# A change to a kernel

A Trainium2 kernel in Tile for eight cores. Each change is traced through the code before it is run; then its result is given, and at the end why.

## The inputs

From the reference program:

~~~python
D_MODEL = 1024
BATCH = 1
SEQ = 256
DEPTH = 2
GRID_W = 64
NA_HEADS = 4
NA_HEAD_DIM = 64
NA_KH = 8
NA_KW = 16
NA_QB = 16
MLA_HEADS = 4
MLA_Q_LORA = 256
MLA_KV_LORA = 128
MLA_NOPE = 64
MLA_ROPE = 32
MLA_V = 64
GQA_HEADS = 8
GQA_KV_HEADS = 2
GQA_HEAD_DIM = 64
N_BRANCHES = 3
FFN_HIDDEN = -(-8 * D_MODEL // (3 * 256)) * 256
Q_BLOCK = 128
ROPE_THETA = 10000.0
AXIAL_THETA = 10000.0
NORM_EPS = 1e-6
N_MOD = 6
kernel_name = "hybrid_na_mla_gqa_encoder"
_drawn_inputs = setup_float32
def setup_float32(seed: int = 0) -> dict:
    key = jax.random.key(0)
    ks = jax.random.split(key, 24)
    f32 = jnp.float32
    def w(k, shape, fan_in):
        return jax.random.normal(k, shape, f32) * fan_in ** -0.5
    def gain(k, shape):
        return 1.0 + 0.02 * jax.random.normal(k, shape, f32)
    L, D = DEPTH, D_MODEL
    return {
        "x": jax.random.normal(ks[0], (BATCH, SEQ, D), f32),
        "c": jax.random.normal(ks[1], (BATCH, D), f32),
        "ada_w": w(ks[2], (L, D, N_MOD * D), D),
        "ada_b": 0.02 * jax.random.normal(ks[3], (L, N_MOD * D), f32),
        "norm_mix_g": gain(ks[4], (L, D)),
        "norm_ffn_g": gain(ks[5], (L, D)),
        "w_in": w(ks[6], (L, D, _in_cols()), D),
        "na_rpb": 0.1 * jax.random.normal(ks[7], (L, NA_HEADS, 2 * NA_KH - 1, 2 * NA_KW - 1), f32),
        "mla_q_norm_g": gain(ks[8], (L, MLA_Q_LORA)),
        "mla_kv_norm_g": gain(ks[9], (L, MLA_KV_LORA)),
        "mla_w_uq": w(ks[10], (L, MLA_Q_LORA, MLA_HEADS * (MLA_NOPE + MLA_ROPE)), MLA_Q_LORA),
        "mla_w_ukv": w(ks[11], (L, MLA_KV_LORA, MLA_HEADS * (MLA_NOPE + MLA_V)), MLA_KV_LORA),
        "gqa_q_norm_g": gain(ks[12], (L, GQA_HEAD_DIM)),
        "gqa_k_norm_g": gain(ks[13], (L, GQA_HEAD_DIM)),
        "w_br_na": w(ks[14], (L, NA_HEADS * NA_HEAD_DIM, D), NA_HEADS * NA_HEAD_DIM),
        "w_br_mla": w(ks[15], (L, MLA_HEADS * MLA_V, D), MLA_HEADS * MLA_V),
        "w_br_gqa": w(ks[16], (L, GQA_HEADS * GQA_HEAD_DIM, D), GQA_HEADS * GQA_HEAD_DIM),
        "w_out": w(ks[17], (L, D, D), D),
        "ffn_w_gate_up": w(ks[18], (L, D, 2 * FFN_HIDDEN), D),
        "ffn_w_down": w(ks[19], (L, FFN_HIDDEN, D), FFN_HIDDEN),
        "final_norm_g": gain(ks[20], (D,)),
    }
def setup_float32(seed=0):
    import zlib
    import numpy as np
    out = dict(_drawn_inputs(seed))
    spreads = {}
    factors = {'norm_mix_g': 6.47,
     'norm_ffn_g': 3.02,
     'na_rpb': 4.574,
     'mla_q_norm_g': 8.0,
     'mla_kv_norm_g': 8.0,
     'gqa_q_norm_g': 8.0,
     'gqa_k_norm_g': 8.0,
     'final_norm_g': 2.969}
    for name, (base, spread) in spreads.items():
        noise = np.random.default_rng([zlib.crc32(name.encode()), seed]).standard_normal(out[name].shape)
        drawn = base * np.exp(spread * noise) if base else spread * noise
        out[name] = __import__('jax').numpy.asarray(drawn.astype(out[name].dtype))
    for name, factor in factors.items():
        out[name] = (out[name] * factor).astype(out[name].dtype)
    return out
def setup_inputs():
    return {k: jnp.asarray(v).astype(jnp.bfloat16) for k, v in setup_float32(0).items()}
~~~

## The kernel

This version passes the check below. Parts that the changes do not touch are left out, as marked.

~~~python
import numpy as np
import ml_dtypes
from concourse import mybir
import concourse.bass as bass
BF = mybir.dt.bfloat16
F16 = mybir.dt.float16
F32 = mybir.dt.float32
ACT = mybir.ActivationFunctionType
ALU = mybir.AluOpType
AX = mybir.AxisListType
ALL8 = ("core_a", "core_b", "hbm")
L, S, D = 2, 256, 1024
FH = 352
EPS = 1e-6
C_F, C_KR, C_KG, C_KN, C_QG, C_QN, C_VG, C_VN = 0, 48, 80, 144, 208, 336, 400, 464
WCOLS = 528
XS = 1.0 / 16
def input_shard_spec():
    return {
        "c": (None, ALL8),
        "ada_w": (None, ALL8, None),
        "w_br_na": (None, None, ALL8),
        "w_br_mla": (None, None, ALL8),
        "w_br_gqa": (None, None, ALL8),
        "w_out": (None, None, ALL8),
        "ffn_w_down": (None, None, ALL8),
    }
def _tables():
# ... lines 29 to 33 left out
    def group(pos):
        ang = (pos[:, None].astype(np.float32) * inv[None, :].astype(np.float32)).astype(np.float64)
        c, s = np.cos(ang), np.sin(ang)
        return np.concatenate([c, c], 1), np.concatenate([-s, s], 1)
# ... lines 38 to 60 left out
    m = np.tile(vflip, (2, 4)).astype(np.float32)
# ... lines 62 to 70 left out
def kernel(tc, ins, outs):
    nc = tc.nc
    ins = {k: v if isinstance(v, bass.AP) else v[:] for k, v in ins.items()}
    pe, dve, act, pool_e, sp = nc.tensor, nc.vector, nc.scalar, nc.gpsimd, nc.sync
# ... lines 75 to 80 left out
    with contextlib.ExitStack() as es:
        cp = es.enter_context(tc.sbuf_pool(name="cp", bufs=1))
        wk = es.enter_context(tc.sbuf_pool(name="wk", bufs=1))
        pp = es.enter_context(tc.psum_pool(name="pp", bufs=1))
        ET = mybir.EngineType
        es.enter_context(tc.manual_schedule(engines={ET.Activation, ET.PE, ET.DVE, ET.Pool, ET.SP}))
        def bank(i, shape, dt=F32, name="bk"):
            return pp.tile(shape, dt, name=name, tag=f"b{i}")
        def dma(out, in_, eng=None):
            in_ = in_ if isinstance(in_, bass.AP) else in_[:]
            (eng or sp).dma_start(out=out, in_=in_)
        def tables(name):
            act.preload_act_table_set(name)
        SILU, LNEXP = "silu_and_others", "natural_log_exp_and_others"
        xn = cp.tile([128, 2, D], BF, name="xn")
        tables(LNEXP)
        dma(xn[:, 0], ins["x"][0][0:128, :], act)
        HC = (118, 117, 117)
        ccol = cp.tile([128, 1], BF, name="ccol")
        dma(ccol[:], ins["c"].rearrange("o d -> d o"))
        ij = cp.tile([128, 2, 128], BF, name="ij")
        dma(ij[:], ij_d[:])
        adap = []
        def load_ada(l, q):
            adap.append(cp.tile([128, 2048], BF, name=f"ada{l}{q}", tag="adap", bufs=5))
            n = 1024 if l + q == 0 else 512
            for o in range(0, 2048, n):
                dma(adap[-1][:, o:o + n], ins["ada_w"][l][:, 2048 * q + o:2048 * q + o + n])
# ... lines 109 to 115 left out
        vec = cp.tile([128, 2, 128], BF, name="vec")
# ... lines 117 to 137 left out
        gr = cp.tile([1, 2, L, 64], BF, name="gr")
        dma(gr[:, 0], ins["gqa_q_norm_g"].unsqueeze(0), pool_e)
        dma(gr[:, 1], ins["gqa_k_norm_g"].unsqueeze(0), pool_e)
        for o_, i_ in vecs:
            dma(o_, i_, pool_e)
        ones = cp.tile([128, 512], BF, name="ones")
        dve.memset(ones[:], 1.0)
        nones = cp.tile([1, 128], BF, name="nones")
        dve.memset(nones[:], -1.0)
        ones32 = cp.tile([128, 128], F32, name="ones32")
        dve.memset(ones32[:], 1.0)
        epst = cp.tile([128, 2], F32, name="epst")
        dve.memset(epst[:, 0:1], EPS)
        dve.memset(epst[:, 1:2], EPS * XS * XS)
        def warm(n, b=7):
            ps = bank(b, [128, 512])
            for _ in range(n):
                pe.matmul(ps[:], lhsT=ones[:, 0:128], rhs=ones[:], start=True, stop=True)
        warm(9)
        ppid = pe.partition_id()
# ... lines 158 to 162 left out
        def load_attn(l, qs, part=("f", "k", "q"), eng=None, hk=hk):
            W = ins["w_in"][l].rearrange("(k p) f -> p k f", p=128)
            if wq[l] is None:
                wq[l] = cp.tile([128, 8, WCOLS], BF, name=f"wq{l}")
# ... lines 167 to 182 left out
        def load_v(l):
            W = ins["w_in"][l].rearrange("(k p) f -> p k f", p=128)
            t2 = ins["w_in"][l][:, 1696:1952].rearrange("(k p) (t f) -> p k t f", p=128, t=2)
            w = wq[l]
            for q in range(1 + l):
                ks = slice(4 * q, 4 * q + 4) if l else slice(0, 8)
                dma(w[:, ks, C_VG:C_VG + 64], t2[:, ks, 1, bass.ds(hk * 64, 64)])
                dma(w[:, ks, C_VN:C_VN + 64], W[:, ks, bass.ds(h * 64 + 512, 64)])
        def load_small(l, eng=None, h=h, hh=hh):
            rb[l] = cp.tile([128, 4, 64], BF, name=f"rb{l}")
            rp = ins["na_rpb"]
            for i in range(2):
                src = bass.AP(rp.tensor, l * 1860 + (5 - i) * 31 - 48,
                              [[465, 4], [62, 2], [1, 64], [31, 4], [1, 64]])
                dma(rb[l][64 * i:64 * i + 64],
                    src[bass.ds(h, 1), bass.ds(hh, 1)].rearrange("a b p r c -> (a b p) r c"), eng)
        def load_lat(l, h=h, eng=None):
            wukv[l] = cp.tile([128, 128], BF, name=f"wukv{l}")
            dma(wukv[l][:], ins["mla_w_ukv"][l][:, bass.ds(h * 128, 128)], eng)
            wuq[l] = cp.tile([128, 2, 96], BF, name=f"wuq{l}")
            wu = ins["mla_w_uq"][l].rearrange("(r a p) f -> a r p f", a=2, p=16)
            for a in range(2):
                dma(wuq[l][:, a], wu[a][:, :, bass.ds(h * 96, 96)], eng)
        def load_gate(l, bs=range(3)):
            if wgt[l] is None:
                wgt[l] = cp.tile([128, 8, 3, 128], BF, name=f"wgt{l}", tag="wgt")
            W = ins["w_in"][l].rearrange("(k p) f -> p k f", p=128)
            for b in bs:
                for q in range(2):
                    ks = slice(4 * q, 4 * q + 4)
                    dma(wgt[l][:, ks, b], W[:, ks, bass.ds(spid * 128 + (1952 + 1024 * b), 128)])
        def load_out(l):
            wbn[l] = cp.tile([128, 4, 128], BF, name=f"wbn{l}")
            dma(wbn[l][0:64], ins["w_br_na"][l].rearrange("(h p) f -> p h f", p=64))
            dma(wbn[l][64:128], ins["w_br_mla"][l].rearrange("(h p) f -> p h f", p=64))
            wbg[l] = cp.tile([128, 4, 128], BF, name=f"wbg{l}")
            wg_ = ins["w_br_gqa"][l].rearrange("(h p) f -> p h f", p=128)
            for q in range(2):
                dma(wbg[l][:, 2 * q:2 * q + 2], wg_[:, 2 * q:2 * q + 2])
            wo[l] = cp.tile([128, 8, 128], BF, name=f"wo{l}")
            w_ = ins["w_out"][l].rearrange("(k p) f -> p k f", p=128)
            for q in range(4):
                dma(wo[l][:, 2 * q:2 * q + 2], w_[:, 2 * q:2 * q + 2])
        def load_gu(l, qs):
            if wgu[l] is None:
                wgu[l] = cp.tile([128, 8, 2, FH], BF, name=f"wgu{l}", tag="wgu")
            W = ins["ffn_w_gate_up"][l].rearrange("(k p) f -> p k f", p=128)
            for gq in qs:
                g, q = gq // 4, gq % 4
                ks = slice(2 * q, 2 * q + 2)
                dma(wgu[l][:, ks, g], W[:, ks, bass.ds(spid * FH + 2816 * g, FH)])
        def load_down(l, qs=(0, 1, 2, 3, None), eng=None):
            if wdn[l] is None:
                wdn[l] = cp.tile([128, 8, 3, 128], BF, name=f"wdn{l}", tag="big3")
            wd = ins["ffn_w_down"][l].rearrange("(r q) f -> r q f", r=8)
            for q in qs:
                if q is None:
                    dma(wdn[l][117:118, :, 0], wd[:, 351:352].rearrange("r n f -> n r f"), eng)
                    continue
                rs_ = slice(2 * q, 2 * q + 2)
                dma(wdn[l][0:117, rs_].rearrange("p r c f -> p r (c f)"),
                    wd[rs_, 0:351].rearrange("r (n c) f -> n r (c f)", c=3), eng)
        nat = cp.tile([128, 2, 160], F32, name="nat")
# ... lines 246 to 249 left out
        load_v(0)
        qpid = pool_e.partition_id()
        q_h = pool_e.snap(qpid // 2)
        q_half = pool_e.snap(qpid % 2)
        q_hh = pool_e.snap(1 - q_half)
        load_lat(0)
        trt = cp.tile([128, 128], F32, name="trt")
        dma(trt[64:128, :], tr_d[bass.ds(half, 1)].rearrange("o p c -> (o p) c"))
        dve.memset(trt[0:64, :], 1.0)
        holds = cp.tile([1, 16], F16, name="holds")
        holds32 = cp.tile([1, 16], F32, name="holds32")
        hold_i = iter(range(16))
        def hold(t):
            i = next(hold_i)
            dma(holds[:, i:i + 1] if t.dtype == F16 else holds32[:, i:i + 1], t)
        load_gate(0, range(1))
        def pair(nm, shape, dt=F16):
            return [cp.tile(shape, dt, name=f"{nm}{l}") for l in range(L)]
        XW = 264
        mod0a = cp.tile([128, 9, 16], F32, name="mod0a")
        mod0b = cp.tile([128, 8, 32], F32, name="mod0b")
        mod1a = cp.tile([128, 8, 16], F32, name="mod1a")
        mod1b = cp.tile([128, 8, 32], F32, name="mod1b")
        both = lambda nm, shape: [cp.tile(shape, F16, name=nm)] * L
        fk = cp.tile([128, 256], F32, name="fk")
        fq = cp.tile([128, 2, 256], F32, name="fq")
# ... lines 276 to 279 left out
        h1 = [cp.tile([128, 8, (XW, 256)[u]], F16, name=f"h1{u}") for u in range(2)]
        sall = [cp.tile([8, 256], F32, name=f"sall{i}") for i in range(3)]
        stok = cp.tile([128, 8, 2], F32, name="stok")
        fin = cp.tile([128, 8, 2, 128], F16, name="fin")
        xo = cp.tile([128, 2, 128], BF, name="xo")
        shared = [mod0a, mod0b, mod1a, mod1b, fk, fq, oall[0], mall[0], xall[0]] + [a[0] for a in aall] + h1 + sall + [stok, fin]
        NS = 27
# ... lines 287 to 289 left out
        def gather(dst, src, pat="R p f -> S p R f"):
            s = cc.sems[next(sem_i)]
            inc = cc.remote_dma_broadcast_einops(dst, src, remote_sem=s, repeat=pat)
            cc.wait_inc(s, inc, acquire=[dst])
        def gather_f(src):
            s = cc.sems[next(sem_i)]
            pat = "R p f -> S (R p) f"
            inc = cc.remote_dma_broadcast_einops(fk[:], src[32:48], remote_sem=s, repeat=pat)
            cc.wait_inc(s, inc, acquire=[fk[:]])
            s = cc.sems[next(sem_i)]
            inc = 0
            for a in range(2):
                inc += cc.remote_dma_broadcast_einops(fq[:, a], src[16 * a:16 * a + 16], remote_sem=s, repeat=pat)
            cc.wait_inc(s, inc, acquire=[fq[:]])
        def bc(ap_, shape):
            return ap_.broadcast_to(shape)
        def stt(out, in0, scalar, in1, op0, op1, eng=None, **kw):
            (eng or dve).scalar_tensor_tensor(out, in0, scalar, in1, op0, op1, **kw)
        flat = lambda a: a.rearrange("p a b -> p (a b)")
        sc = cp.tile([128, 4], F32, name="sc")
        dve.tensor_scalar(sc[:, 0:1], ccol[:], -80.0, None, ALU.max)
        act.activation(sc[:, 1:2], sc[:, 0:1], ACT.Exp, scale=-1.0)
        dve.tensor_scalar(sc[:, 2:3], sc[:, 1:2], 1.0, None, ALU.add)
        dve.reciprocal(sc[:, 2:3], sc[:, 2:3])
        dve.tensor_tensor(sc[:, 3:4], sc[:, 2:3], ccol[:], ALU.mult)
        cs = cp.tile([128, 2], BF, name="cs")
# ... lines 316 to 318 left out
        id32 = cp.tile([128, 128], F32, name="id32")
        dve.tensor_copy(id32[:], ident)
        def mod_mm(ws, b, js=None, ps=None):
            n = 16 * len(ws)
            if ps is None:
                ps = bank(b, [128, n, 2])
            for j in js or range(n):
                pe.matmul(ps[:, j], lhsT=ws[j // 16][:, 128 * (j % 16):128 * (j % 16) + 128], rhs=cs[:],
                          start=True, stop=True)
            return ps
        def mod_send(ps, n, dst):
            m = wk.tile([128, n], F32, name=f"mp{n}")
            dve.tensor_reduce(out=m[:], in_=ps[:], axis=AX.X, op=ALU.add)
            gather(dst if isinstance(dst, bass.AP) else dst[:], m[:])
        mods = pair("mods", [128, 48], F32)
        def mod_sum(src, l, o, n):
            r_ = wk.tile([128, n], F32, name=f"mr{n}")
            dve.tensor_reduce(out=r_[:], in_=src[:].rearrange("p r f -> p f r"), axis=AX.X, op=ALU.add)
            b0 = rows["ada_b"] + 48 * l + o
            dve.tensor_tensor(mods[l][:, o:o + n], r_[:], vt[:, b0:b0 + n], ALU.add)
# ... lines 339 to 341 left out
        ssx = cp.tile([128, 3], F32, name="ssx")
        junk = [wk.tile([128, D], BF, name="junk", tag=("P", "PT")[t]) for t in range(2)]
# ... lines 344 to 352 left out
        lnx = wk.tile([128, 2], F32, name="lnx")
        rt0 = cp.tile([128, 3], F32, name="rt0")
        act.activation(lnx[:], ssx[:, 0:2], ACT.Ln, bias=epst[:, 1:2], scale=XS * XS / D)
        act.activation(rt0[:, 0:2], lnx[:], ACT.Exp, scale=-0.5)
        cosg, sing, wuqg, wukvg, rbm = ([None] * L for _ in range(5))
        g4 = lambda x: x.rearrange("p (g a b) -> p g a b", a=2, b=16)
        def prep_tab(l, b):
            tabs, muls = [], []
            for q in range(2):
# ... lines 362 to 364 left out
                def mm(o_, i_, sg):
                    pe.matmul(o_, lhsT=(ones, nones)[sg][0:1, 0:128], rhs=i_, start=True, stop=True)
                if q == 0:
                    mm(pk[:, :, 0:32], ones[0:1, 0:64].rearrange("o (t c) -> o t c", t=2), 0)
                    for o_, i_ in ((pk[:, :, 32:96], 1), (pq, 0)):
                        mm(o_, bc(gr[:, i_, l].unsqueeze(1), [1, 2, 64]), 0)
                else:
                    for a in range(2):
                        sg = 1 - a
# ... lines 374 to 377 left out
                t_ = cp.tile([128, 320], F32, name=f"tab{l}{q}")
# ... lines 379 to 384 left out
        def prep_w(l, part):
            if part == 0:
                wukvg[l] = cp.tile([128, 128], F32, name=f"wukvg{l}")
                r = rows["mkv"] + l
                pool_e.tensor_scalar(wukvg[l][:], wukv[l][:], vt[:, r:r + 1], None, ALU.mult)
                return
            wuqg[l] = cp.tile([128, 2, 128], F32, name=f"wuqg{l}")
            sc_ = 96.0 ** -0.5
            for k in range(2):
                g = vt[:, rows["mq"] + 2 * l + k:rows["mq"] + 2 * l + k + 1]
                pool_e.tensor_scalar(wuqg[l][:, k, 0:96], wuq[l][:, k], g, sc_, ALU.mult, ALU.mult)
                for p_ in range(2):
                    pool_e.tensor_copy(wuqg[l][:, k, 96 + 16 * p_:112 + 16 * p_],
                                       wuqg[l][:, k, 80 - 16 * p_:96 - 16 * p_])
        def prep_mask(l):
            e = pool_e if l else dve
            rbm[l] = cp.tile([128, 256], BF, name=f"rbm{l}")
            t_ = wk.tile([128, 256], BF, name="rbt")
            mk = lambda i: bc(mask[:, i].unsqueeze(1), [128, 4, 64])
            t3 = t_[:].rearrange("p (r c) -> p r c", r=4)
            e.tensor_tensor(t3, rb[l][:], mk(0), ALU.mult)
            e.tensor_tensor(rbm[l][:].rearrange("p (r c) -> p r c", r=4), t3, mk(1), ALU.add)
        mask = cp.tile([128, 2, 64], BF, name="mask")
        dma(mask[:], mask_d[:, :, 0:64], pool_e)
        load_small(0, pool_e, q_h, q_hh)
        vps = bank(2, [128, 2, 128], BF)
        for i in range(2):
            pe.transpose(vps[:, i], vec[:, i], ident)
        R0 = wk.tile([128, 256], F32, name="Rf", tag="Rf")
        vt = cp.tile([128, 256], F32, name="vt")
        dve.tensor_copy(vt[:], flat(vps[:]))
        b0 = rows["ada_b"]
        dve.tensor_copy(mod0a[:, 8, 0:8], vt[:, b0:b0 + 8])
        dve.tensor_scalar(mod0a[:, 8, 8:16], vt[:, b0 + 8:b0 + 16], 1.0, None, ALU.add)
        dg32 = cp.tile([128, 2, 128], F32, name="dg32")
        for t in range(2):
            pool_e.tensor_scalar(dg32[:, t], id32[:], rt0[:, t:t + 1], None, ALU.mult)
        dve.tensor_copy(rt0[:, 2:3], rt0[:, bass.ds(dhalf, 1)])
        id16 = cp.tile([128, 128], F16, name="id16")
        pool_e.tensor_copy(id16[:], ident)
        tab_mul = prep_tab(0, 6)
        warm(4, 3)
        tab_mul[0]()
        dve.tensor_reduce(out=mods[0][:, 0:16], in_=mod0a[:].rearrange("p r f -> p f r"), axis=AX.X, op=ALU.add)
        A0 = cp.tile([128, 8], F32, name="A0")
        stt(A0[:], mods[0][:, 8:16], XS, vt[:, rows["mix"]:rows["mix"] + 8], ALU.mult, ALU.mult)
        h0 = [cp.tile([128, 8, (XW, 256)[u]], F16, name=f"h0{u}") for u in range(2)]
        sh16 = [cp.tile([128, 8], F16, name=f"sh{l}") for l in range(L)]
        dve.tensor_copy(sh16[0][:], mods[0][:, 0:8])
        tab_mul[1]()
        for j in range(8):
            act.activation(h0[0][:, j, 0:256], xT[j % 4][:, j // 4], ACT.Copy, scale=A0[:, j:j + 1])
            stt(h0[1][:, j], xT[j % 4][:, j // 4], A0[:, j:j + 1], h0[0][:, j, 0:256], ALU.mult, ALU.subtract)
        dve.tensor_scalar(h0[0][:, :, 256:257], mods[0][:, 0:8].unsqueeze(2), 0.5, None, ALU.mult)
        Aown, gown = [[None, None] for _ in range(L)], [[None, None] for _ in range(L)]
        def own_cols_a():
            Aown[1][0] = cp.tile([128, 1], F32, name="Aown10")
            g0 = rows["mix"] + 8
            t_ = wk.tile([128, 8], F32, name="aown")
            stt(t_[:], mods[1][:, 8:16], 1.0, vt[:, g0:g0 + 8], ALU.add, ALU.mult)
            dve.tensor_scalar(Aown[1][0][:], t_[:, bass.ds(dpid, 1)], XS, None, ALU.mult)
        def own_cols(l, i):
            b = 24 * i
            if i == 1:
                Aown[l][i] = cp.tile([128, 1], F32, name=f"Aown{l}{i}")
                g0 = rows[("mix", "ffn")[i]] + 8 * l
                t_ = wk.tile([128, 8], F32, name="aown")
                stt(t_[:], mods[l][:, b + 8:b + 16], 1.0, vt[:, g0:g0 + 8], ALU.add, ALU.mult)
                dve.tensor_scalar(Aown[l][i][:], t_[:, bass.ds(dpid, 1)], XS, None, ALU.mult)
            gown[l][i] = cp.tile([128, 1], F32, name=f"gown{l}{i}")
            dve.tensor_scalar(gown[l][i][:], mods[l][:, b + 16:b + 24][:, bass.ds(dpid, 1)],
                              0.5 if i == 0 else 1.0, None, ALU.mult)
        btok = cp.tile([128, WCOLS], F32, name="btok")
        def attn_bias_rows():
            dve.tensor_copy(sh16[1][:], mods[1][:, 0:8])
            dve.tensor_scalar(h1[0][:, :, 256:257], mods[1][:, 0:8].unsqueeze(2), 0.5, None, ALU.mult)
        def ffn_bias(l):
            dve.tensor_copy(xall[l][:, :, 256:257], mods[l][:, 24:32].unsqueeze(2))
        def attn_bias_tok(l, a, n, b):
            ps = bank(b, [128, n])
            def mm(ks):
                for k in ks:
                    pe.matmul(ps[:], lhsT=bc(sh16[l][:, k:k + 1], [128, 128]), rhs=wq[l][:, k, a:a + n],
                              start=k == 0, stop=k == 7)
            return mm, lambda: (dve.tensor_copy if l else act.copy)(btok[:, a:a + n], ps[:])
        def rstd_mm(sa, b):
            ps = bank(b, [128, 256])
            pe.matmul(ps[:], lhsT=ones32[0:8, :], rhs=sa[:], start=True, stop=True)
            return ps
        def rstd_act(ps):
            l_ = wk.tile([128, 256], F32, name="lnr")
            act.activation(l_[:], ps[:], ACT.Ln, bias=epst[:, 1:2], scale=XS * XS / D)
            r_ = wk.tile([128, 256], F32, name="Rf", tag="Rf")
            act.activation(r_[:], l_[:], ACT.Exp, scale=-0.5)
            return r_
        def rstd_tile(sa, b):
            return rstd_act(rstd_mm(sa, b))
        def rstd_tok(sa, own, b):
            ps = bank(b, [128, 2])
            for t in range(2):
                pe.matmul(ps[:, t:t + 1], lhsT=sa[:, 128 * t:128 * t + 128], rhs=ones32[0:8, 0:1], start=True, stop=True)
            l_ = wk.tile([128, 2], F32, name="lnt")
            act.activation(l_[:], ps[:, 0:2], ACT.Ln, bias=epst[:, 1:2], scale=XS * XS / D)
            r_ = wk.tile([128, 3], F32, name="rtok")
            act.activation(r_[:, 0:2], l_[:], ACT.Exp, scale=-0.5)
            if own:
                dve.tensor_copy(r_[:, 2:3], r_[:, bass.ds(dhalf, 1)])
            return r_
        xres = cp.tile([128, 256], F32, name="xres")
        gfr = cp.tile([128, 128], BF, name="gfr")
        fg = ins["final_norm_g"]
        def attention(l, H, sa):
            w = wq[l]
            own = bass.ds(phalf, 128)
            chunk = [slice(0, 128), slice(128, 256)]
            pc = [bank(2, [128, 208]), bank(3, [128, 208])]
            po = bank(5, [128, 192])
            lhs = lambda u, k, i: H[u][:, k, own] if i == 2 else H[u][:, k, chunk[i]]
            out = (pc[0], pc[1], po)
            cols = (slice(0, 208), slice(0, 208), slice(208, 400))
            lo = ((0, 144), (0, 144), (0, 128))
            order = [(k, i) for k in range(8) for i in range(2)] if l == 0 else [(k, i) for i in range(2) for k in range(8)]
            if l == 0:
                ma, ea = attn_bias_tok(0, 0, 144, 6)
            def hi_mm(k, i):
                pe.matmul(out[i][:], lhsT=lhs(0, k, i), rhs=w[:, k, cols[i]], start=k == 0, stop=False)
            def lo_mm(i, k):
                a, b = lo[i]
                pe.matmul(out[i][:, a:b], lhsT=lhs(1, k, i), rhs=w[:, k, cols[i].start + a:cols[i].start + b],
                          start=False, stop=k == 7)
# ... lines 515 to 518 left out
                if l == 0 and i == 1 and k > 0:
                    lo_mm(0, k - 1)
                    lo_mm(1, k - 1)
            R = None if l else R0
            p_v = None
            def v_mm(t):
                nonlocal p_v
                if p_v is None:
                    p_v = bank(4, [128, 2, 128])
                for k in range(8):
                    pe.matmul(p_v[:, t], lhsT=H[0][:, k, chunk[t]], rhs=w[:, k, C_VG:C_VG + 128],
                              start=k == 0, stop=k == 7)
            if l > 0:
                rt = rstd_tok(sa, True, 4)
                for i in range(2):
                    for k in range(8):
                        lo_mm(i, k)
            else:
                rt = rt0
                lo_mm(0, 7)
                lo_mm(1, 7)
# ... lines 540 to 542 left out
            def ev(out, in_, r, col):
                n = in_.shape[-1]
                stt(out, in_, rt[:, r:r + 1], btok[:, col:col + n], ALU.mult, ALU.add)
            def evs(out, in_, r):
                act.activation(out, in_, ACT.Copy, scale=rt[:, r:r + 1])
            T = wk.tile([128, 320], F32, name="T", tag="T")
            FT = wk.tile([128, 2, 48], F32, name="FT")
            Fs = wk.tile([48, 256], F32, name="Fs")
            K2 = wk.tile([128, 2, 128], F32, name="K2", tag="K2")
            KG = wk.tile([128, 2, 128], F32, name="KG", tag="KG")
            qn = wk.tile([128, 64], F32, name="qn")
            vv = wk.tile([128, 2, 128], F16, name="vv")
            st = wk.tile([128, 8], F32, name="st")
            rs = wk.tile([128, 8], F32, name="rs")
            rs2 = wk.tile([128, 4], F32, name="rs2")
            lnst = wk.tile([128, 8], F32, name="lnst")
            j1 = wk.tile([128, 256], F32, name="j1")
            j2 = wk.tile([128, 64], F32, name="j2")
            ra = wk.tile([128, 320], F32, name="ra", tag="ra")
            rbb = wk.tile([128, 320], F32, name="rbb", tag="rbb")
            v4 = lambda x, a, b: x[:, a:b].rearrange("p (g a b) -> p g a b", a=2, b=16)
            def rope_sin(a, b):
                for q in range(2):
                    pool_e.tensor_tensor(v4(rbb, a, b)[:, :, q], v4(T, a, b)[:, :, 1 - q], v4(sing[l], a, b)[:, :, q],
                                         ALU.mult)
            dve.memset(rs[:, 4:5], 1.0)
            ktmp = wk.tile([128, 2, 64], F32, name="ktmp")
            for t in range(2):
# ... lines 571 to 578 left out
            for t in range(2):
                pe.transpose(p_F[:, t], FT[:, t], id32[:])
            for k in range(6, 8):
                hi_mm(k, 2)
# ... lines 583 to 586 left out
            for t in range(2):
                kg = T[:, 96 * t + 32:96 * t + 96]
                stt(j2[:], kg, 1.0 / 64, kg, ALU.mult, ALU.mult, accum_out=st[:, t:t + 1])
            act.copy(Fs[:], flat(p_F[:]))
            act.activation(lnst[:, 0:2], st[:, 0:2], ACT.Ln, bias=epst[:, 0:1])
            act.activation(rs2[:, 0:2], lnst[:, 0:2], ACT.Exp, scale=-0.5)
            if l == 0:
                eb()
# ... lines 595 to 599 left out
            if l == 0:
# ... lines 601 to 606 left out
                load_gu(0, range(2))
            else:
                hold(Fs[0:1, 0:1])
                load_gate(1, range(1, 3))
# ... lines 611 to 619 left out
            for t in range(2):
                act.activation(KG[:, t].rearrange("p (a b) -> p a b", a=2),
                               bc(ktmp[:, t].unsqueeze(1), [128, 2, 64]), ACT.Copy, scale=rs2[:, t:t + 1])
            ev(qn[:], po[:, 128:192], 2, C_QN)
            ev(T[:, 192:320], po[:, 0:128], 2, C_QG)
            rope_sin(192, 320)
            GW = 257
            pgs = [None] * 3
            def gate_mm(b, ks=range(8)):
                if pgs[b] is None:
                    pgs[b] = bank((1, 7, 4)[b], [128, GW])
                for k in ks:
                    pe.matmul(pgs[b][:], lhsT=wgt[l][:, k, b], rhs=H[0][:, k, 0:GW], start=k == 0, stop=k == 7)
# ... lines 633 to 635 left out
            p_q2 = bank(0, [128, 128])
            cqT, ckvT = fq, fk[:]
            knT = wk.tile([64, 256], F32, name="knT", tag="knT")
            kfT = wk.tile([128, 256], F32, name="kfT", tag="kfT")
            kgT = wk.tile([128, 256], F32, name="kgT", tag="kgT")
            qfT = wk.tile([128, 128], F32, name="qfT")
            qnT = wk.tile([64, 128], F32, name="qnT")
            qgT = wk.tile([128, 128], F32, name="qgT")
            v_mm(0)
            for t in range(2):
                pe.transpose(p_k2[:, t], K2[:, t], id32[:])
            pe.transpose(p_qn[:], qn[:], id32[:])
            pe.matmul(p_s0[:], lhsT=jblk, rhs=rbm[l][:], start=True, stop=False)
            for t in range(2):
                pe.transpose(p_kg[:, t], KG[:, t], id32[:])
            dve.tensor_copy(knT[:], flat(p_k2[0:64]))
            act.mul(qnT[:], p_qn[:], 0.125)
            act.copy(kgT[:], flat(p_kg[:]))
            dve.tensor_tensor(ra[:, 192:320], T[:, 192:320], cosg[l][:, 192:320], ALU.mult)
            for i in range(2):
                qg = T[:, 192 + 64 * i:256 + 64 * i]
                stt(j2[:], qg, 1.0 / 64, qg, ALU.mult, ALU.mult, accum_out=st[:, 6 + i:7 + i])
            qr = wk.tile([128, 128], F32, name="qr")
            dve.tensor_tensor(qr[:], ra[:, 192:320], rbb[:, 192:320], ALU.add)
            act.activation(lnst[:, 6:8], st[:, 6:8], ACT.Ln, bias=epst[:, 0:1])
            act.activation(rs[:, 6:8], lnst[:, 6:8], ACT.Exp, scale=-0.5)
            act.copy(kfT[64:128], flat(p_k2[64:128]))
            pe.matmul(p_s0[:], lhsT=qnT[:], rhs=knT[:], start=False, stop=True)
            pe.transpose(p_q2[:], qr[:], id32[:])
            dve.tensor_copy(qgT[:], p_q2[:])
            sqk = wk.tile([128, 256], F32, name="sqk")
            sqc = wk.tile([128, 2, 128], F32, name="sqc")
            ckvn = wk.tile([128, 256], F32, name="ckvn")
            RK = wk.tile([128, 256], F32, name="RK")
            pool_e.tensor_tensor(sqk[:], ckvT, ckvT, ALU.mult)
            cq_own = cqT[:].rearrange("p a (t c) -> p a t c", t=2)[:, :, bass.ds(q_half, 1)].rearrange("p a t c -> p a (t c)")
            pool_e.tensor_tensor(sqc[:], cq_own, cq_own, ALU.mult)
            p_rk = bank(2, [128, 256])
            pe.matmul(p_rk[:], lhsT=ones32[:], rhs=sqk[:], start=True, stop=True)
            act.activation(RK[:], p_rk[:], ACT.Ln, bias=epst[:, 0:1], scale=1.0 / 128)
            act.activation(RK[:], RK[:], ACT.Exp, scale=-0.5)
            p_s2, p_s3 = bank(3, [128, 256]), bank(6, [128, 256])
            p_s = [p_s0[:], None, p_s2[:], p_s3[:]]
            P = wk.tile([128, 4, 256], F16, name="P", tag="P")
            sums = wk.tile([128, 4], F32, name="sums")
            mx = wk.tile([128, 4], F32, name="mx")
            nb = wk.tile([128, 4], F32, name="nb")
            rsu = wk.tile([128, 4], F32, name="rsu")
            PT = wk.tile([128, 4, 2, 128], F16, name="PT", tag="PT")
            vm = wk.tile([128, 2, 64], F16, name="vm")
            def smax(i):
                rmax(i)
                rexp(i)
            def rmax(i):
                dve.tensor_reduce(out=mx[:, i:i + 1], in_=p_s[i], axis=AX.X, op=ALU.max)
                stt(nb[:, i:i + 1], mx[:, i:i + 1], -1.0, rs[:, 4 + i:5 + i], ALU.mult, ALU.mult)
            def rexp(i):
                act.activation(P[:, i], p_s[i], ACT.Exp, bias=nb[:, i:i + 1], scale=rs[:, 4 + i:5 + i],
                               accum_out=sums[:, i:i + 1])
            smax(0)
            for i in range(2):
                pe.matmul(p_s[2 + i], lhsT=qgT[64 * i:64 * i + 64], rhs=kgT[64 * i:64 * i + 64], start=True, stop=True)
            p_q5 = bank(5, [128, 388])
            p_k, p_q = p_q5[0:64, 0:256], p_q5[:, 256:384]
            pe.matmul(p_k, lhsT=wukvg[l][:, 0:64], rhs=ckvT, start=True, stop=True)
            for i in range(2):
                pe.matmul(p_q, lhsT=wuqg[l][:, i], rhs=cqT[:, i, own], start=i == 0, stop=i == 1)
            for i in range(2):
                pe.matmul(p_q5[:, 384:385], lhsT=sqc[:, i], rhs=ones32[:, 0:1], start=i == 0, stop=i == 1)
            v_mm(1)
            rmax(2)
            rmax(3)
            dve.tensor_tensor(kfT[0:64], p_k, RK[0:64], ALU.mult)
            dve.tensor_tensor(qfT[:], p_q, trt[:], ALU.mult)
            rexp(2)
            rexp(3)
            act.activation(lnst[:, 5:6], p_q5[:, 384:385], ACT.Ln, bias=epst[:, 0:1], scale=1.0 / 256)
            act.activation(rs[:, 5:6], lnst[:, 5:6], ACT.Exp, scale=-0.5)
            pool_e.tensor_tensor(ckvn[:], ckvT, RK[:], ALU.mult)
            p_s1 = bank(0, [128, 256])
            p_s[1] = p_s1[:]
            pe.matmul(p_s1[:], lhsT=qfT[:], rhs=kfT[:], start=True, stop=True)
            p_vmb = bank(7, [128, 132])
            p_vm = p_vmb[:, 0:128].rearrange("p (t c) -> p t c", t=2)
            for t in range(2):
                pe.matmul(p_vm[:, t], lhsT=ckvn[:, 128 * t:128 * t + 128], rhs=wukvg[l][:, 64:128],
                          start=True, stop=True)
            vb = wk.tile([128, 2], F32, name="vb")
            dve.memset(vb[:], 0.0)
            for k in range(8):
                pe.matmul(p_vmb[0:64, 128:129], lhsT=w[:, k, C_VN:C_VN + 64], rhs=sh16[l][:, k:k + 1], start=k == 0, stop=k == 7)
            for k in range(8):
                for a in range(2):
                    pe.matmul(p_vmb[64 * a:64 * a + 64, 129:130], lhsT=w[:, k, C_VG:C_VG + 64], rhs=sh16[l][:, k:k + 1],
                              start=k == 0, stop=k == 7)
            gate_mm(0)
            if l > 0:
                ps_r = rstd_mm(sa, 3)
            else:
                ps_r = bank(3, [128, 256])
                pe.matmul(ps_r[:], lhsT=ones32[:], rhs=flat(dg32[:]), start=True, stop=True)
            p_pt = [bank(b_, [128, 2, 2, 128], F16) for b_ in (2, 6)]
            ppt = {0: p_pt[0][:, 0], 2: p_pt[0][:, 1], 3: p_pt[1][:, 0], 1: p_pt[1][:, 1]}
            def srec(i):
                dve.reciprocal(rsu[:, i:i + 1], sums[:, i:i + 1])
            def snorm(i):
                dve.tensor_scalar(P[:, i], P[:, i], rsu[:, i:i + 1], None, ALU.mult)
                for t in range(2):
                    pe.transpose(ppt[i][:, t], P[:, i, 128 * t:128 * t + 128], id16[:])
            for t in range(2):
                dve.tensor_scalar(vv[:, t], p_v[:, t], rt[:, t:t + 1], None, ALU.mult)
            smax(1)
            act.copy(vm[:], p_vm)
            act.copy(vb[:, 1:2], p_vmb[:, 129:130])
            act.copy(vb[0:64, 0:1], p_vmb[0:64, 128:129])
            if l > 0:
                R = rstd_act(ps_r)
            else:
                act.copy(R0[:], ps_r[:])
            for i in (0, 2, 3):
                srec(i)
                snorm(i)
            srec(1)
            snorm(1)
            gate_mm(1, range(2))
            act.copy(PT[:, 0:4:2], p_pt[0][:])
            dve.tensor_copy(PT[:, 1], ppt[1])
            (dve.tensor_copy if l else act.copy)(PT[:, 3], ppt[3])
            p_o = bank(5, [128, 2, 128])
            V = [lambda t: vv[:, t, 64:128], lambda t: vm[:, t], lambda t: vv[:, t, 0:64], lambda t: vv[:, t, 0:64]]
            for i in (0, 2, 1, 3):
                for t in range(2):
                    pe.matmul(p_o[64 * (i % 2):64 * (i % 2) + 64, i // 2], lhsT=V[i](t), rhs=PT[:, i, t],
                              start=t == 0, stop=t == 1)
            oT = wk.tile([128, 2, 128], F16, name="oT")
            for a in range(2):
                dve.tensor_scalar(oT[:, a], p_o[:, a], vb[:, a:a + 1], None, ALU.add)
            gather(oall[l][:].rearrange("p r a b -> p r (a b)"), flat(oT[:]))
            hold(oT[0:1, 0, 0:1])
            if l == 1:
                load_gu(1, range(6))
            if l == 0:
# ... lines 778 to 781 left out
                for t in range(2):
                    pe.transpose(xps[:, t], xo[:, t], ident)
                dve.tensor_copy(xres[:], flat(xps[:]))
            tables(SILU)
            gate_mm(1, range(2, 8))
            gate_mm(2)
            ps_b = mod_mm(adap[1:3] if l == 0 else adap[4:6], 2)
            gb = wk.tile([128, 3], F32, name="gb")
            out = []
            for b in range(3):
                t_ = wk.tile([128, 256], F32, name=f"gate{b}")
                g_ = wk.tile([128, 256], F32, name="graw", bufs=2)
                dve.tensor_copy(gb[:, b:b + 1], pgs[b][:, 256:257])
                dve.tensor_tensor(g_[:], pgs[b][:, 0:256], R[:], ALU.mult)
                act.activation(t_[:], g_[:], ACT.Tanh, bias=gb[:, b:b + 1], scale=0.5)
                out.append(t_)
            mod_send(ps_b, 32, (mod0b, mod1b)[l])
            return out
        def pre_scale(a, l, i):
            xA = wk.tile([128, 256], F32, name="xA")
            gA = wk.tile([128, 1], F32, name="gA")
            dve.tensor_scalar(xA[:], xres[:], a, None, ALU.mult)
            dve.tensor_scalar(gA[:], gown[l][i][:], a, None, ALU.mult)
            return lambda out, ps: stt(out, ps, gA[:, 0:1], xA[:], ALU.mult, ALU.add)
        def add_res(l, i, ps):
            stt(xres[:], ps, gown[l][i][:, 0:1], xres[:], ALU.mult, ALU.add)
        def squares():
            sq = wk.tile([128, 256], F32, name="sq")
            act.activation(sq[:], xres[:], ACT.Square)
            ps = bank(6, [1, 256])
            pe.matmul(ps[:], lhsT=ones32[:, 0:1], rhs=sq[:], start=True, stop=True)
            row = wk.tile([1, 256], F32, name="ssrow", bufs=2)
            act.copy(row[:], ps[:])
            return row
        H, sa = h0, None
        for l in range(L):
            gt = attention(l, H, sa)
            O = oall[l]
            p_n, p_m, p_g = bank(2, [128, 256]), bank(3, [128, 256]), bank(5, [128, 256])
# ... lines 821 to 826 left out
            for b, p_ in enumerate((p_n, p_m, p_g)):
                m_ = wk.tile([128, 256], F32, name=f"mg{b}", tag=("ckv", "K2", "cq")[b])
                stt(m_[:], gt[b][:], 1.0, p_[:], ALU.add, ALU.mult)
                ms.append(m_)
            m01 = wk.tile([128, 256], F32, name="m01", tag="KG")
            dve.tensor_tensor(m01[:], ms[0][:], ms[1][:], ALU.add)
            mg = wk.tile([128, 256], F16, name="mg")
# ... lines 834 to 837 left out
            if l == 0:
# ... lines 839 to 844 left out
                warm(8)
            else:
                load_gu(1, range(6, 8))
                load_down(1, (0, 1))
# ... lines 849 to 857 left out
            xa = wk.tile([128, 256], F16, name="xa")
# ... lines 859 to 868 left out
            if l == 0:
                load_down(0, eng=act)
            else:
                load_down(1, (2, 3, None), eng=act)
                dma(gfr[:], bass.AP(fg.tensor, fg.offset, [[0, 128], [1, D]])[:, bass.ds(apid * 128, 128)], act)
            if l == 0:
# ... lines 875 to 879 left out
                warm(5)
            else:
                warm(3)
            X = xall[l]
            R = None
            bk = ((0, 1), (2, 5), (0, 1))
            p_d = bank(3, [128, 256])
            for c in range(3):
                n = HC[c]
                pg, pu = bank(bk[c][0], [128, 257]), bank(bk[c][1], [128, 257])
                bgu = wk.tile([128, 2], F32, name="bgu", bufs=3)
                for p_, g in ((pg, 0), (pu, 1)):
                    for k in range(8):
                        pe.matmul(p_[0:n], lhsT=wgu[l][:, k, g, c::3], rhs=X[:, k, 0:257], start=k == 0, stop=k == 7)
                        if k == 5 and R is None:
                            R = rstd_tile(sall[2 * l], 4)
                            tables(SILU)
                tg = wk.tile([128, 256], F32, name="tg", tag=("kfT", "knT", "kgT")[c])
                dve.tensor_copy(bgu[0:n, 0:1], pg[0:n, 256:257])
                dve.tensor_tensor(tg[0:n], pg[0:n, 0:256], R[0:n], ALU.mult)
                sl = wk.tile([128, 256], F32, name="sl", bufs=2)
                act.activation(sl[0:n], tg[0:n], ACT.Silu, bias=bgu[0:n, 0:1])
                tu = wk.tile([128, 256], F32, name="tu", tag=("T", "ra", "rbb")[c])
                dve.tensor_copy(bgu[0:n, 1:2], pu[0:n, 256:257])
                dve.tensor_tensor(tu[0:n], pu[0:n, 0:256], R[0:n], ALU.mult)
                a_ = wk.tile([128, 256], F16, name=f"act{c}")
# ... lines 906 to 915 left out
            def down(c):
                n = HC[c]
                for r in range(8):
                    pe.matmul(p_d[:], lhsT=wdn[l][0:n, r, c], rhs=aall[c][l][0:n, r],
                              start=c == 0 and r == 0, stop=c == 2 and r == 7)
# ... lines 921 to 926 left out
            if l == 0:
                xs = wk.tile([128, 2, 256], F16, name="xs")
# ... lines 929 to 942 left out
                e2()
                H, sa = h1, sall[1]
        xh = wk.tile([128, 256], F16, name="xh")
        stt(xh[:], p_d[:], gown[1][1][:, 0:1], xres[:], ALU.mult, ALU.add)
        p_f = [bank(i, [128, 128], F16) for i in range(2)]
        sst = wk.tile([128, 2], F32, name="sst")
        yf = wk.tile([128, 2, 128], F16, name="yf")
        jf = wk.tile([128, 128], F32, name="jf")
# ... lines 951 to 956 left out
        gather(stok[:], sst[:])
        gather(fin[:].rearrange("p r t f -> p r (t f)"), flat(yf[:]))
        ssum = wk.tile([128, 2], F32, name="ssum")
        dve.tensor_reduce(out=ssum[:], in_=stok[:].rearrange("p r t -> p t r"), axis=AX.X, op=ALU.add)
        rt = wk.tile([128, 2], F32, name="rtf")
        act.activation(ssum[:], ssum[:], ACT.Ln, bias=epst[:, 0:1], scale=1.0 / D)
        act.activation(rt[:], ssum[:], ACT.Exp, scale=-0.5)
        obs = [wk.tile([128, 8, 128], BF, name=f"ob{t}", tag=("P", "PT")[t]) for t in range(2)]
        for t, c in ((0, 0), (0, 4), (1, 0)):
            n = 8 if t else 4
            dve.tensor_scalar(obs[t][:, c:c + n], fin[:, c:c + n, t], rt[:, t:t + 1], None, ALU.mult)
            dma(outs[0][0][128 * t:128 * t + 128, 128 * c:128 * (c + n)],
                obs[t][:, c:c + n].rearrange("p r f -> p (r f)"), act if t else sp)
~~~

## The check

Each version is built for the chip and then run in the instruction-level simulator with its race detector on. The run must end, and the outputs must be finite and agree with the reference within bounds. A version can fail by a data race, a semaphore race, a deadlock, NaN or inf, wrong values, a read of memory that it has not written, or a refusal by the build. The simulator fills memory that was never written with NaN and refuses most reads of bytes that still belong to an earlier tile. Tile gives a tile its slot at its first write; tiles of one tag take their slots in the order in which the code first writes them, while other ready work may be reordered; a deadlock over slots is found when the kernel is built.

## Change 1, to the kernel above

~~~diff
--- before.py
+++ after.py
@@ -410,15 +410,12 @@
         vps = bank(2, [128, 2, 128], BF)
         for i in range(2):
             pe.transpose(vps[:, i], vec[:, i], ident)
-        R0 = wk.tile([128, 256], F32, name="Rf", tag="Rf")
+        R0 = wk.tile([128, 256], F32, name="R0")
         vt = cp.tile([128, 256], F32, name="vt")
         dve.tensor_copy(vt[:], flat(vps[:]))
         b0 = rows["ada_b"]
         dve.tensor_copy(mod0a[:, 8, 0:8], vt[:, b0:b0 + 8])
         dve.tensor_scalar(mod0a[:, 8, 8:16], vt[:, b0 + 8:b0 + 16], 1.0, None, ALU.add)
-        dg32 = cp.tile([128, 2, 128], F32, name="dg32")
-        for t in range(2):
-            pool_e.tensor_scalar(dg32[:, t], id32[:], rt0[:, t:t + 1], None, ALU.mult)
         dve.tensor_copy(rt0[:, 2:3], rt0[:, bass.ds(dhalf, 1)])
         id16 = cp.tile([128, 128], F16, name="id16")
         pool_e.tensor_copy(id16[:], ident)
@@ -454,6 +451,7 @@
             gown[l][i] = cp.tile([128, 1], F32, name=f"gown{l}{i}")
             dve.tensor_scalar(gown[l][i][:], mods[l][:, b + 16:b + 24][:, bass.ds(dpid, 1)],
                               0.5 if i == 0 else 1.0, None, ALU.mult)
+        dg32 = cp.tile([128, 2, 128], F32, name="dg32")
         btok = cp.tile([128, WCOLS], F32, name="btok")
         def attn_bias_rows():
             dve.tensor_copy(sh16[1][:], mods[1][:, 0:8])
@@ -519,7 +517,6 @@
                 if l == 0 and i == 1 and k > 0:
                     lo_mm(0, k - 1)
                     lo_mm(1, k - 1)
-            R = None if l else R0
             p_v = None
             def v_mm(t):
                 nonlocal p_v
@@ -674,6 +671,7 @@
             pe.matmul(p_rk[:], lhsT=ones32[:], rhs=sqk[:], start=True, stop=True)
             act.activation(RK[:], p_rk[:], ACT.Ln, bias=epst[:, 0:1], scale=1.0 / 128)
             act.activation(RK[:], RK[:], ACT.Exp, scale=-0.5)
+            p_ss = bank(0, [128, 1])
             p_s2, p_s3 = bank(3, [128, 256]), bank(6, [128, 256])
             p_s = [p_s0[:], None, p_s2[:], p_s3[:]]
             P = wk.tile([128, 4, 256], F16, name="P", tag="P")
@@ -693,47 +691,39 @@
                 act.activation(P[:, i], p_s[i], ACT.Exp, bias=nb[:, i:i + 1], scale=rs[:, 4 + i:5 + i],
                                accum_out=sums[:, i:i + 1])
             smax(0)
+            def s_mm(i):
+                pe.matmul(p_s[2 + i], lhsT=qgT[64 * i:64 * i + 64], rhs=kgT[64 * i:64 * i + 64], start=True, stop=True)
+            s_mm(0)
             for i in range(2):
-                pe.matmul(p_s[2 + i], lhsT=qgT[64 * i:64 * i + 64], rhs=kgT[64 * i:64 * i + 64], start=True, stop=True)
-            p_q5 = bank(5, [128, 388])
-            p_k, p_q = p_q5[0:64, 0:256], p_q5[:, 256:384]
+                pe.matmul(p_ss[:], lhsT=sqc[:, i], rhs=ones32[:, 0:1], start=i == 0, stop=i == 1)
+            p_k5, p_q = bank(5, [64, 256]), bank(1, [128, 128])
+            p_k = p_k5[:]
             pe.matmul(p_k, lhsT=wukvg[l][:, 0:64], rhs=ckvT, start=True, stop=True)
             for i in range(2):
-                pe.matmul(p_q, lhsT=wuqg[l][:, i], rhs=cqT[:, i, own], start=i == 0, stop=i == 1)
-            for i in range(2):
-                pe.matmul(p_q5[:, 384:385], lhsT=sqc[:, i], rhs=ones32[:, 0:1], start=i == 0, stop=i == 1)
-            v_mm(1)
+                pe.matmul(p_q[:], lhsT=wuqg[l][:, i], rhs=cqT[:, i, own], start=i == 0, stop=i == 1)
+            s_mm(1)
+            act.activation(lnst[:, 5:6], p_ss[:], ACT.Ln, bias=epst[:, 0:1], scale=1.0 / 256)
+            act.activation(rs[:, 5:6], lnst[:, 5:6], ACT.Exp, scale=-0.5)
             rmax(2)
+            dve.tensor_tensor(kfT[0:64], p_k, RK[0:64], ALU.mult)
+            dve.tensor_tensor(qfT[:], p_q[:], trt[:], ALU.mult)
             rmax(3)
-            dve.tensor_tensor(kfT[0:64], p_k, RK[0:64], ALU.mult)
-            dve.tensor_tensor(qfT[:], p_q, trt[:], ALU.mult)
             rexp(2)
             rexp(3)
-            act.activation(lnst[:, 5:6], p_q5[:, 384:385], ACT.Ln, bias=epst[:, 0:1], scale=1.0 / 256)
-            act.activation(rs[:, 5:6], lnst[:, 5:6], ACT.Exp, scale=-0.5)
             pool_e.tensor_tensor(ckvn[:], ckvT, RK[:], ALU.mult)
+            for t in range(2):
+                pool_e.tensor_scalar(dg32[:, t], id32[:], rt[:, t:t + 1], None, ALU.mult)
             p_s1 = bank(0, [128, 256])
             p_s[1] = p_s1[:]
             pe.matmul(p_s1[:], lhsT=qfT[:], rhs=kfT[:], start=True, stop=True)
-            p_vmb = bank(7, [128, 132])
-            p_vm = p_vmb[:, 0:128].rearrange("p (t c) -> p t c", t=2)
-            for t in range(2):
-                pe.matmul(p_vm[:, t], lhsT=ckvn[:, 128 * t:128 * t + 128], rhs=wukvg[l][:, 64:128],
+            v_mm(1)
+            p_vmb = bank(7, [128, 2, 64])
+            for t in range(2):
+                pe.matmul(p_vmb[:, t], lhsT=ckvn[:, 128 * t:128 * t + 128], rhs=wukvg[l][:, 64:128],
                           start=True, stop=True)
             vb = wk.tile([128, 2], F32, name="vb")
             dve.memset(vb[:], 0.0)
-            for k in range(8):
-                pe.matmul(p_vmb[0:64, 128:129], lhsT=w[:, k, C_VN:C_VN + 64], rhs=sh16[l][:, k:k + 1], start=k == 0, stop=k == 7)
-            for k in range(8):
-                for a in range(2):
-                    pe.matmul(p_vmb[64 * a:64 * a + 64, 129:130], lhsT=w[:, k, C_VG:C_VG + 64], rhs=sh16[l][:, k:k + 1],
-                              start=k == 0, stop=k == 7)
             gate_mm(0)
-            if l > 0:
-                ps_r = rstd_mm(sa, 3)
-            else:
-                ps_r = bank(3, [128, 256])
-                pe.matmul(ps_r[:], lhsT=ones32[:], rhs=flat(dg32[:]), start=True, stop=True)
             p_pt = [bank(b_, [128, 2, 2, 128], F16) for b_ in (2, 6)]
             ppt = {0: p_pt[0][:, 0], 2: p_pt[0][:, 1], 3: p_pt[1][:, 0], 1: p_pt[1][:, 1]}
             def srec(i):
@@ -742,35 +732,44 @@
                 dve.tensor_scalar(P[:, i], P[:, i], rsu[:, i:i + 1], None, ALU.mult)
                 for t in range(2):
                     pe.transpose(ppt[i][:, t], P[:, i, 128 * t:128 * t + 128], id16[:])
-            for t in range(2):
+            def v_ev(t):
                 dve.tensor_scalar(vv[:, t], p_v[:, t], rt[:, t:t + 1], None, ALU.mult)
             smax(1)
-            act.copy(vm[:], p_vm)
-            act.copy(vb[:, 1:2], p_vmb[:, 129:130])
-            act.copy(vb[0:64, 0:1], p_vmb[0:64, 128:129])
-            if l > 0:
-                R = rstd_act(ps_r)
-            else:
-                act.copy(R0[:], ps_r[:])
+            act.copy(vm[:], p_vmb[:])
             for i in (0, 2, 3):
                 srec(i)
                 snorm(i)
+            for t in range(2):
+                v_ev(t)
             srec(1)
             snorm(1)
-            gate_mm(1, range(2))
-            act.copy(PT[:, 0:4:2], p_pt[0][:])
+            p_vb = bank(4, [128, 2])
+            for k in range(8):
+                pe.matmul(p_vb[0:64, 0:1], lhsT=w[:, k, C_VN:C_VN + 64], rhs=sh16[l][:, k:k + 1], start=k == 0, stop=k == 7)
+            for k in range(8):
+                for a in range(2):
+                    pe.matmul(p_vb[64 * a:64 * a + 64, 1:2], lhsT=w[:, k, C_VG:C_VG + 64], rhs=sh16[l][:, k:k + 1],
+                              start=k == 0, stop=k == 7)
+            act.copy(PT[:, 0], ppt[0])
+            dve.tensor_copy(PT[:, 2], ppt[2])
+            act.copy(PT[:, 3], ppt[3])
             dve.tensor_copy(PT[:, 1], ppt[1])
-            (dve.tensor_copy if l else act.copy)(PT[:, 3], ppt[3])
+            act.copy(vb[:, 1:2], p_vb[:, 1:2])
+            act.copy(vb[0:64, 0:1], p_vb[0:64, 0:1])
             p_o = bank(5, [128, 2, 128])
             V = [lambda t: vv[:, t, 64:128], lambda t: vm[:, t], lambda t: vv[:, t, 0:64], lambda t: vv[:, t, 0:64]]
             for i in (0, 2, 1, 3):
                 for t in range(2):
                     pe.matmul(p_o[64 * (i % 2):64 * (i % 2) + 64, i // 2], lhsT=V[i](t), rhs=PT[:, i, t],
                               start=t == 0, stop=t == 1)
+            ps_r = bank(3, [128, 256])
+            pe.matmul(ps_r[:], lhsT=ones32[:], rhs=flat(dg32[:]), start=True, stop=True)
             oT = wk.tile([128, 2, 128], F16, name="oT")
             for a in range(2):
                 dve.tensor_scalar(oT[:, a], p_o[:, a], vb[:, a:a + 1], None, ALU.add)
             gather(oall[l][:].rearrange("p r a b -> p r (a b)"), flat(oT[:]))
+            R = R0
+            dve.tensor_copy(R[:], ps_r[:])
             hold(oT[0:1, 0, 0:1])
             if l == 1:
                 load_gu(1, range(6))
@@ -783,7 +782,7 @@
                     pe.transpose(xps[:, t], xo[:, t], ident)
                 dve.tensor_copy(xres[:], flat(xps[:]))
             tables(SILU)
-            gate_mm(1, range(2, 8))
+            gate_mm(1)
             gate_mm(2)
             ps_b = mod_mm(adap[1:3] if l == 0 else adap[4:6], 2)
             gb = wk.tile([128, 3], F32, name="gb")
~~~

### Trace

1. The hunks, in diff order.
 - R0 leaves tag "Rf" for its own tag, and the early `dg32` tile with its two Pool writes goes.
 - `dg32` (cp, 1 KiB per partition) is declared after `own_cols`.
 - `R = None if l else R0` is removed.
 - `p_ss = bank(0, [128, 1])` is added.
 - `p_q5` in bank 5 splits into `p_ss` (b0), `p_k5` (b5) and `p_q` (b1). The score matmuls become `s_mm`, `v_mm(1)` moves after `p_s1`, and Pool fills `dg32` per layer.
 - `p_vmb` (b7) shrinks, and the bias columns go to `p_vb` (b4). `rstd_mm(sa, 3)` disappears and `ps_r` (b3) is always built from `dg32`. PT copies are split.
 - `gate_mm(1)` runs whole, after `tables(SILU)`.

2. Is R bound wherever it is read? The only printed reader in attention is `dve.tensor_tensor(g_[:], pgs[b][:, 0:256], R[:], ALU.mult)`, after `R = R0` and `dve.tensor_copy(R[:], ps_r[:])`. R0 is never assigned inside attention, so it stays the outer tile. Names in the omitted lines cannot be checked. The printed reads are covered.

3. Does R0 collide with FFN use? Before, R0 and `r_` shared "Rf". Now `r_` holds "Rf" alone, in FFN 0 and then FFN 1. R0 is written in layer 0, read by three gate multiplies, and rewritten in layer 1. The rewrite and those reads are all DVE instructions on one tracked tile, so Tile orders them. Growth is 256 × 4 = 1024 bytes per partition; the total cannot be formed from the printed lines.

4. Does `dg32` give the right R in layer 1? Pool writes `id32 * rt[:, t:t+1]`. In layer 1, `rt = rstd_tok(sa, True, 4)` has columns 0 and 1 equal to exp(-0.5 ln(...)) for tokens p and 128+p. The matmul with all-ones `ones32` gives ps_r[m, 128t+c] = rt[c, t]. `rstd_mm` summed the same eight rows of `sa` through the same Ln and Exp. The values therefore agree. In layer 0, rt is `rt0`, the old source. Pool operands are all SBUF; `id32` is written at setup by `dve.tensor_copy(id32[:], ident)`. Layer 1's Pool writes follow layer 0's PE read of `dg32`, a write-after-read that Tile tracks.

5. Bank 0: the sequence is `p_q2`, `p_ss`, `p_s1`. `p_q2` is last read by `dve.tensor_copy(qgT[:], p_q2[:])`; `s_mm(0)`, ahead of `p_ss` on PE, needs qgT anyway. `p_ss` takes two matmuls with start at i=0 and stop at i=1, over sqc written by Pool. ACT reads it with the Ln into `lnst[:, 5:6]`, and `p_s1` then waits on that read. Could ACT be stuck ahead of the Ln? Its earlier work is RK and `rexp(0)`, fed by `p_rk`, `p_s0` and `nb`, all issued earlier. No cycle is found.

6. Bank 1: `p_q` is a new tenant before `pgs[0]`. The homes of `p_s0`, `p_k2`, `p_qn` and `p_kg` are in omitted lines. Their final reads are all printed: knT, qnT, kgT, kfT[64:128], and `smax(0)` for `p_s0`. Each precedes the first `p_q` matmul in the code, so whichever of them held bank 1 is finished without needing a later PE instruction. `qfT` reads `p_q[:]`, after which `gate_mm(0)` takes the bank. Before the change `p_q` was an AP and now is a tile; the uses are `p_q[:]`, which is legal.

7. Bank 5: `po` is last read by the two `ev` calls; `p_k5` is [64, 256], read at partitions 0-63 against `RK[0:64]`. `p_o` follows after kfT. Shapes match.

8. Bank 4: `p_v` half 0 is written early, half 1 after `p_s1`. The start of half 1 clears bits over the bank but not data, as the Trainium skill's PSUM page says, so half 0 survives complete. Readers are `v_ev(0)` and `v_ev(1)`. `p_vb` first writes after both. DVE reaches `v_ev` after `snorm(3)`, needing `p_s1` for `rmax(1)`, P[3] from `rexp(3)` and earlier results; PE needs nothing after `p_vb` to let DVE get there. `snorm(1)` transposes precede `p_vb` on PE, and their P[1] comes from `rexp(1)` on ACT, fed by `p_s1`. No cycle.

9. Are all read words of `p_vb` written? Column 0 covers partitions 0-63, read as `p_vb[0:64, 0:1]`. Column 1 is written at partitions 0-63 and 64-127, interleaved over k = 0..7. Those two open groups lie in different quadrants, so neither start clears the other. Column 0's group is complete before column 1's first start. `vb` is memset by DVE first, so `vb[64:128, 0]` is zero. `pgs[2]` enters bank 4 after both ACT copies of vb.

10. Bank 2: `act.copy(PT[:, 0], ppt[0])` and `dve.tensor_copy(PT[:, 2], ppt[2])` read one bank from two engines. Could they collide? Colliding reads are a hardware error by the same PSUM page, but both are views of the single tile `p_pt[0]`, and Tile serializes two engines on one bank within a tensor. Bank 6's pair for PT 3 and 1 is alike, and no loop of waits arises: ACT does 0 then 3, DVE 2 then 1. All four heads of PT are filled.

11. Bank 7: `p_vmb` [128, 2, 64] gets two complete matmuls, and the second's start leaves data. `act.copy(vm[:], p_vmb[:])` matches [128, 2, 64]. `gate_mm(1)` then runs k = 0..7 with a start at 0, including column 256. Bank 3: `ps_r` follows `rexp(2)`, the last reader of `p_s2`. The omitted `xps` bank is unseen; in code order all of `p_vb`, `p_o` and `ps_r` have had their reads by then.

12. Softmax order: `rs[:, 5:6]` is written before `smax(1)`; `rmax(2)` follows `s_mm(0)`, `rmax(3)` follows `s_mm(1)`. Removing the layer-1 read of `sa` for `rstd_mm` drops no needed acquire, because `rstd_tok` reads the same buffer. Remote rewrites of fk and fq in layer 1 remain behind layer 0's oall exchange. In each core that exchange follows kfT, qfT and vm, and also `rs5`, through P[1].

13. No failure was found on the printed lines. The riskiest access is `p_q` in bank 1 ahead of `pgs[0]`; the final reads listed in step 6 and the `qfT` multiply close its two ends. Residual risk is the 1 KiB growth and the omitted bank assignments. The forecast is that the version passes.

Verdict before the run: it passes the check (chance of passing: 88 in 100).

### Result

The version passed the check.

## Why change 1 passed

A near version deadlocked:

~~~text
concourse.bass_interp.DeadlockException: Deadlock detected!
Tile Rf_954 (needed by I-955, InstActivation from kernel.py::476) is waiting for a slot of tag 'Rf' (without tag= or offset=, a tile's tag is its name) of pool 'wk' (bufs=1); all of that tag's slots are held by Rf_288.
Tile bk_1010 (needed by I-1013, InstMatmult from kernel.py::892) is waiting for a slot of tag 'b0' of pool 'pp' (bufs=1); all of that tag's slots are held by bk_941.
If the tiles on a line above must be live at the same time, raise bufs= for their tag or give some of them another tag.
[cut]
~~~

From that version to this one:

~~~diff
--- before.py
+++ after.py
@@ -411,5 +411,5 @@
         for i in range(2):
             pe.transpose(vps[:, i], vec[:, i], ident)
-        R0 = wk.tile([128, 256], F32, name="Rf", tag="Rf")
+        R0 = wk.tile([128, 256], F32, name="R0")
         vt = cp.tile([128, 256], F32, name="vt")
         dve.tensor_copy(vt[:], flat(vps[:]))
~~~

The change could most easily have broken at the slot of `R0`. In layer 1 the reciprocal-rms tile is no longer a fresh one: `R = R0` followed by `dve.tensor_copy(R[:], ps_r[:])` writes the same outer tile in both layers, so R0 stays live until the layer-1 gate multiplies `dve.tensor_tensor(g_[:], pgs[b][:, 0:256], R[:], ALU.mult)`. Between the two, FFN 0 calls `rstd_tile`, whose `r_ = wk.tile([128, 256], F32, name="Rf", tag="Rf")` needs the tag's slot, and the pool has `bufs=1`.

The line that keeps it right is `R0 = wk.tile([128, 256], F32, name="R0")`: R0 has its own tag, and "Rf" serves only the FFN tiles.

The near version differs only in that line, with `tag="Rf"`. Its message says that tile Rf_954, needed by an activation, waits while the tag's slots are held by Rf_288, which is R0: giving R0 alone another tag ends the deadlock. R0's release waits on layer-1 readers, which depend on FFN 0, which needs Rf_954: a cycle. The `b0` line likely follows from it, since the FFN's bank 0 tile cannot be read and freed without R. In the kernel before the change, layer 1 used `rstd_act(ps_r)`, a new tile, so R0 ended in layer 0. The rule comes from the code and the message.

The trace in hindsight. The forecast was right. Step 3 decided it: R0 out of "Rf", rewritten in layer 1, with `r_` alone under that tag. It asked about colliding bytes and ordering, and did not say that sharing the tag would now deadlock at build. Step 3 could have added that before the change layer 1's attention also took a tile of "Rf", through `rstd_act(ps_r)`. The 1024 bytes recount as 256 × 4. The pass settles the space doubt and the omitted bank assignments in steps 6 and 11 as far as the simulator goes; step 2's doubt over unseen uses of R is settled likewise. Chip behaviour: not run.

To carry over. When a change makes a tile from an earlier phase live on into a later one, check that no other tile of its tag must be written between in a pool with too few slots; here one slot, or a separate tag, decided between a build deadlock and a pass.
